# A change to a kernel

A Trainium2 kernel in Tile for eight cores. Each change is traced through the code before it is run; then its result is given, and at the end why.

## The inputs

From the reference program:

~~~python
D_MODEL = 1024
BATCH = 1
SEQ = 512
DEPTH = 1
D_MIX = D_MODEL
MOBA_HEADS = 8
MOBA_HEAD_DIM = 64
D_MOBA = MOBA_HEADS * MOBA_HEAD_DIM
GMLP_GROUPS = 8
GMLP_GROUP_DIM = 64
D_GMLP = GMLP_GROUPS * GMLP_GROUP_DIM
D_IN_PROJ = 3 * D_MOBA + 2 * D_GMLP
MOBA_BLOCK = 256
MOBA_TOPK = 3
Q_CHUNK = 128
GMLP_CHUNK = 128
NUM_BUCKETS = 32
REL_MAX_DISTANCE = 128
D_FF = -(-(8 * D_MODEL) // (3 * 256)) * 256
EPS = 1e-6
NEG = -1e9
kernel_name = 'hybrid_moba_chunked_gmlp_block'
_drawn_inputs = setup_float32
def setup_float32(seed: int = 0) -> dict:
    key = jax.random.key(0)
    ks = jax.random.split(key, 16)
    def nrm(k, shape, scale):
        return jax.random.normal(k, shape, jnp.float32) * scale
    return {
        'x': nrm(ks[0], (BATCH, SEQ, D_MODEL), 1.0),
        'rel_bias': nrm(ks[1], (NUM_BUCKETS, MOBA_HEADS), 0.3),
        'norm_mix': 1.0 + nrm(ks[2], (DEPTH, D_MODEL), 0.05),
        'w_in': nrm(ks[3], (DEPTH, D_MODEL, D_IN_PROJ), D_MODEL ** -0.5),
        'gmlp_ln_g': 1.0 + nrm(ks[4], (DEPTH, D_GMLP), 0.05),
        'gmlp_ln_b': nrm(ks[5], (DEPTH, D_GMLP), 0.02),
        'w_spatial': nrm(ks[6], (DEPTH, GMLP_GROUPS, GMLP_CHUNK, GMLP_CHUNK), GMLP_CHUNK ** -0.5),
        'b_spatial': 1.0 + nrm(ks[7], (DEPTH, GMLP_GROUPS, GMLP_CHUNK), 0.1),
        'out_norm_b': 1.0 + nrm(ks[8], (DEPTH, D_MOBA), 0.05),
        'out_norm_a': 1.0 + nrm(ks[9], (DEPTH, D_GMLP), 0.05),
        'w_out': nrm(ks[10], (DEPTH, D_MIX, D_MODEL), D_MIX ** -0.5),
        'norm_ffn': 1.0 + nrm(ks[11], (DEPTH, D_MODEL), 0.05),
        'w_gate': nrm(ks[12], (DEPTH, D_MODEL, D_FF), D_MODEL ** -0.5),
        'w_up': nrm(ks[13], (DEPTH, D_MODEL, D_FF), D_MODEL ** -0.5),
        'w_down': nrm(ks[14], (DEPTH, D_FF, D_MODEL), D_FF ** -0.5),
        'norm_final': 1.0 + nrm(ks[15], (D_MODEL,), 0.05),
    }
def setup_float32(seed=0):
    import zlib
    import numpy as np
    out = dict(_drawn_inputs(seed))
    spreads = {}
    factors = {'gmlp_ln_g': 3.917, 'gmlp_ln_b': 21.745}
    for name, (base, spread) in spreads.items():
        noise = np.random.default_rng([zlib.crc32(name.encode()), seed]).standard_normal(out[name].shape)
        drawn = base * np.exp(spread * noise) if base else spread * noise
        out[name] = __import__('jax').numpy.asarray(drawn.astype(out[name].dtype))
    for name, factor in factors.items():
        out[name] = (out[name] * factor).astype(out[name].dtype)
    return out
def setup_inputs():
    return {k: jnp.asarray(v).astype(jnp.bfloat16) for k, v in setup_float32(0).items()}
~~~

## The kernel

This version passes the check below.

~~~python
import math
from contextlib import ExitStack
import ml_dtypes
import numpy as np
import concourse.bass as bass
from concourse import mybir
from concourse.kernels.custom_comms.mesh import (
    tile_mesh_allgather_device,
    tile_mesh_alltoall_device,
)
ALU = mybir.AluOpType
ACT = mybir.ActivationFunctionType
AX = mybir.AxisListType
BF = mybir.dt.bfloat16
F32 = mybir.dt.float32
GROUPS = [list(range(8))]
ALL = ("core_a", "core_b", "hbm")
EPS = 1e-6
NEG = -1e9
def input_shard_spec():
    return {
        "rel_bias": (None, ALL),
        "gmlp_ln_g": (None, ALL),
        "gmlp_ln_b": (None, ALL),
        "w_spatial": (None, ALL, None, None),
        "b_spatial": (None, ALL, None),
        "w_gate": (None, None, ALL),
        "w_up": (None, None, ALL),
        "w_down": (None, ALL, None),
    }
def bucket_onehot():
    w = np.arange(640)
    dist = 511 - w
    n = np.maximum(dist, 0)
    nf = np.maximum(n, 16).astype(np.float32)
    large = 16 + (
        np.log(nf / np.float32(16)) / np.float32(math.log(128 / 16)) * np.float32(16)
    ).astype(np.int32)
    bucket = np.where(n < 16, n, np.minimum(large, 31))
    oh = np.zeros((33, 640), np.float32)
    oh[bucket, w] = 1.0
    oh[:, dist < 0] = 0.0
    oh[32, dist < 0] = NEG
    return oh.astype(ml_dtypes.bfloat16)
def const_bf16():
    c = np.zeros((128, 386), np.float32)
    p = np.arange(128)
    c[p, p] = 1.0
    c[p, 128 + 127 - p] = 1.0
    c[:, 256:384] = p[None, :] >= p[:, None]
    c[:64, 384] = 1.0 / 512
    c[64:, 385] = 1.0 / 512
    return c.astype(ml_dtypes.bfloat16)
def const_f32():
    p = np.arange(128)
    c = np.zeros((128, 160), np.float32)
    c[:, :128] = (p[:, None] % 32 == p[None, :] % 32) / 1024.0
    c[:, 128:] = (p[:, None] % 32 == np.arange(32)[None, :]) / 4.0
    return c
MT = [(0, 128), (128, 128), (256, 96)]
EXPSET = "exp_and_others"
def kernel(tc, ins, outs):
    nc = tc.nc
    out = outs[0]
    x = ins["x"][0]
    onehot_d = nc.inline_tensor(bucket_onehot(), name="bucket_onehot")
    cbf_d = nc.inline_tensor(const_bf16(), name="const_bf")
    cf_d = nc.inline_tensor(const_f32(), name="const_f")
    E = mybir.EngineType
    with ExitStack() as es:
        sb = es.enter_context(tc.sbuf_pool(name="sb", bufs=1))
        pp = es.enter_context(tc.psum_pool(name="pp", bufs=7))
        ps1 = es.enter_context(tc.psum_pool(name="ps1", bufs=1))
        es.enter_context(
            tc.manual_schedule(engines={E.PE, E.Activation, E.DVE, E.SP})
        )
        misc = ps1.tile([128, 512], F32, name="misc")
        def T(shape, dt, name):
            return sb.tile(shape, dt, name=name)
        def bank(name):
            return pp.tile([128, 512], F32, name=name, tag="bank")
        def small(name):
            return misc[:, 0:256]
        def mm(o, l, r, start=True, stop=True, **kw):
            nc.tensor.matmul(o, l, r, start=start, stop=stop, **kw)
        q2 = nc.scalar
        gq = nc.gpsimd
        xt = [T([128, 1024], BF, f"xt{i}") for i in range(4)]
        w_sb = T([128, 8, 320], BF, "w_sb")
        wv = ins["w_in"][0].rearrange("(k p) (c h j) -> p k c h j", p=128, c=5, h=8)
        def load_x(i):
            return (q2 if i < 2 else nc.sync).dma_start(out=xt[i][:], in_=x[128 * i : 128 * i + 128, :])
        load_x(0)
        cbf = T([128, 386], BF, "cbf")
        q2.dma_start(out=cbf[:, 0:128], in_=cbf_d[:, 0:128])
        load_x(1)
        nc.scalar.preload_act_table(ACT.Gelu_apprx_tanh)
        ident, anti, triu = cbf[:, 0:128], cbf[:, 128:256], cbf[:, 256:384]
        sel = cbf[:, 384:386]
        grows = T([8, 128], BF, "grows")
        gq.dma_start(out=grows[:], in_=ins["norm_mix"][0].rearrange("(k p) -> k p", p=128))
        tblc = T([33, 1], BF, "tblc")
        oh = T([33, 640], BF, "oh")
        gq.dma_start(out=tblc[0:32, :], in_=ins["rel_bias"][:, :])
        pid = nc.sync.partition_id()
        nc.sync.dma_start(out=oh[:], in_=onehot_d[:, :])
        def load_w(slot, c):
            nc.sync.dma_start(
                out=w_sb[:, :, 64 * slot : 64 * slot + 64],
                in_=wv[:, :, c, bass.ds(pid, 1), :].rearrange("p k o j -> p k (o j)"),
            )
        xr = [T([128, 256], BF, f"xr{h}") for h in range(2)]
        late = []
        DEPTH = 3
        def load_late(o, i):
            d = nc.sync.dma_start(out=o, in_=i)
            late.append(d.ins)
            if len(late) > DEPTH:
                tc.add_manual_dep(
                    d.ins, late[-1 - DEPTH].name,
                    mybir.DependencyInfo(mybir.DependencyClass.Sync, mybir.DependencyReason.DATA),
                    reason="bound the loads in flight",
                )
        rb = T([128, 5], BF, "rb")
        toep = T([128, 512], BF, "toep")
        dr = es.enter_context(tc.tile_pool(name="dr", bufs=1, space=bass.MemoryType.DRAM))
        rb_d = dr.tile([1, 640], BF, name="rb_d")
        def store_bias():
            nc.sync.dma_start(out=rb_d[:].rearrange("o (b p) -> p (o b)", p=128), in_=rb[:])
        def load_toep():
            src = rb_d[:]
            nc.sync.dma_start(out=toep[:], in_=bass.AP(src.tensor, src.offset, [[1, 128], [1, 512]]))
        growf = T([8, 128], BF, "growf")
        gfT = T([128, 8], F32, "gfT")
        gfin = T([128, 256], BF, "gfin")
        wo = T([128, 8, 1024], BF, "wo")
        wov = ins["w_out"][0].rearrange("(h r d) n -> h d r n", h=2, r=8)
        wg = T([128, 8, 352], BF, "wg")
        wu = T([128, 8, 352], BF, "wu")
        wd = T([128, 3, 1024], BF, "wd")
        def load_xr_piece(h, j):
            nc.sync.dma_start(
                out=xr[h][32 * j : 32 * j + 32, :],
                in_=x[bass.ds(pid * 32 + 256 * h, 32), 256 * j : 256 * j + 256],
            )
        def load_gain_piece(t, src, j):
            nc.sync.dma_start(
                out=t[32 * j : 32 * j + 32, :],
                in_=src[256 * j : 256 * j + 256].unsqueeze(0).broadcast_to([32, 256]),
            )
        def load_rest():
            wos = [
                (wo[64 * hh : 64 * hh + 64, r0 : r0 + 2, :], wov[hh, :, r0 : r0 + 2, :])
                for r0 in range(0, 8, 2)
                for hh in range(2)
            ]
            for n, (o, i) in enumerate(wos):
                load_late(o, i)
                load_small(1 if small_loads else 0)
                if n % 2:
                    load_xr_piece(0, n // 2)
            for k0 in range(0, 8, 4):
                for t, nm in ((wg, "w_gate"), (wu, "w_up")):
                    load_late(
                        t[:, k0 : k0 + 4, :],
                        ins[nm][0].rearrange("(k p) n -> p k n", p=128)[:, k0 : k0 + 4, :],
                    )
            for m, (o, sz) in enumerate(MT):
                load_late(wd[0:sz, m, :], ins["w_down"][0, o : o + sz, :])
                load_xr_piece(1, m)
            load_xr_piece(1, 3)
            for j in range(4):
                load_gain_piece(gfin, ins["norm_final"], j)
        wsp = T([128, 128], BF, "wsp")
        bsp = T([1, 128], BF, "bsp")
        lnb = T([1, 64], BF, "lnb")
        lng = T([128, 64], BF, "lng")
        growo = T([8, 128], BF, "growo")
        cf = T([128, 160], F32, "cf")
        pair, selt = cf[:, 0:128], cf[:, 128:160]
        small_loads = [
            (cbf[:, 128:386], cbf_d[:, 128:386]),
            (wsp[:], ins["w_spatial"][0, 0]),
            (cf[:], cf_d[:, :]),
        ]
        def load_small(n):
            for _ in range(n):
                o, i = small_loads.pop(0)
                nc.sync.dma_start(out=o, in_=i)
        for o, i in (
            (lnb[:], ins["gmlp_ln_b"][0:1, :]),
            (bsp[:], ins["b_spatial"][0]),
            (lng[:], ins["gmlp_ln_g"][0:1, :].broadcast_to([128, 64])),
            (growo[:, 0:64], ins["out_norm_b"][0].rearrange("(k p) -> k p", p=64)),
            (growo[:, 64:128], ins["out_norm_a"][0].rearrange("(k p) -> k p", p=64)),
            (growf[:], ins["norm_ffn"][0].rearrange("(k p) -> k p", p=128)),
        ):
            first = gq.dma_start(out=o, in_=i)
        for stream in ("s0", "s1", "y0", "y1", "h00", "h01", "h10", "h11", "z00", "z01", "z10", "z11", "o0", "o1"):
            tc.hold_ready_signals(GROUPS, first.ins, stream=stream)
        zero = T([128, 256], BF, "zero")
        nc.vector.memset(zero[:], 0.0)
        nhalf = T([128, 2], F32, "nhalf")
        nc.vector.memset(nhalf[:], -0.5)
        ones1 = T([1, 64], BF, "ones1")
        nc.vector.memset(ones1[:], 1.0)
        onec = T([128, 1], BF, "onec")
        nc.vector.memset(onec[:], 1.0)
        ones = T([128, 128], BF, "ones")
        nc.vector.memset(ones[:], 1.0)
        nc.vector.memset(tblc[32:33, :], 1.0)
        v_sb = T([128, 4, 64], BF, "v_sb")
        def warm(n):
            ps = bank("warm")
            for _ in range(n):
                mm(ps[0:1, 0:256], zero[:, 0:1], zero[:])
        def rsqrt_pool(name, src, n):
            t = T([128, n], F32, f"{name}_t")
            nc.vector.tensor_scalar(t[:], src, EPS, None, ALU.add)
            r = T([128, n], F32, f"{name}_r")
            nc.gpsimd.tensor_tensor(r[:], t[:], nhalf[:, 0:n], ALU.pow)
            return r
        kT = T([64, 512], BF, "kT")
        gT = T([128, 8], F32, "gT")
        goT = T([128, 8], F32, "goT")
        st = [
            {"ms": T([128, 2], F32, f"ms{h}")} for h in range(2)
        ]
        def rel_bias_mm():
            bps = st[0]["bps"] = bank("bias")
            for b in range(5):
                mm(bps[:, b : b + 1], oh[:, 128 * b : 128 * b + 128], tblc[:])
        def mix_gain_mm():
            mm(misc[:, 8:16], grows[:], ident[0:8, 0:8])
        def bias_gain_out():
            nc.vector.tensor_copy(rb[:], misc[:, 0:5])
            nc.vector.tensor_copy(gT[:], misc[:, 8:16])
        def sq_act(i):
            junk = T([128, 1024], BF, f"junka{i}")
            nc.scalar.activation(
                junk[:], xt[i][:], ACT.Square, scale=1.0 / 32, accum_out=st[i // 2]["ms"][:, i % 2 : i % 2 + 1]
            )
        def sq_dve(i):
            junk = T([128, 1024], BF, f"junkb{i}")
            nc.vector.scalar_tensor_tensor(
                junk[:], xt[i][:], 1.0 / 1024, xt[i][:],
                ALU.mult, ALU.mult, accum_out=st[i // 2]["ms"][:, i % 2 : i % 2 + 1],
            )
        def x_rstd(h):
            s = st[h]
            s["rs"] = T([128, 2], F32, f"rs{h}")
            me = s["me"] = T([128, 2], F32, f"me{h}")
            nc.vector.tensor_scalar(me[:], s["ms"][:], EPS, None, ALU.add)
            nc.gpsimd.tensor_tensor(s["rs"][:], me[:], nhalf[:], ALU.pow)
        def x_diag(h):
            s = st[h]
            s["dg"] = T([128, 2, 128], BF, f"dg{h}")
            for c in range(2):
                (nc.vector, nc.gpsimd)[h].tensor_scalar(
                    s["dg"][:, c, :], ident, s["rs"][:, c : c + 1], None, ALU.mult
                )
        def x_bcast(h):
            s = st[h]
            s["ps_rbc"] = bank(f"ps_rbc{h}")
            for c in range(2):
                mm(s["ps_rbc"][:, 128 * c : 128 * c + 128], ones[:], s["dg"][:, c, :])
        def x_bcast_out(h):
            s = st[h]
            s["rbc"] = T([128, 256], BF, f"rbc{h}")
            nc.scalar.copy(s["rbc"][:], s["ps_rbc"][:, 0:256])
        def transposes(h, c):
            if c == 0:
                st[h]["hT"] = T([128, 8, 256], BF, f"hT{h}")
            for kh in range(2):
                ps = st[h][f"ps_t{c}{kh}"] = bank(f"ps_t{h}{c}{kh}")
                for k in range(4):
                    kk = 4 * kh + k
                    mm(ps[:, 128 * k : 128 * k + 128], xt[2 * h + c][:, 128 * kk : 128 * kk + 128], ident)
        def transposes_out(h, c, kh, on_act):
            hT = st[h]["hT"]
            psv = st[h][f"ps_t{c}{kh}"][:].rearrange("p (k t) -> p k t", k=4)
            if on_act:
                for k in range(4):
                    kk = 4 * kh + k
                    nc.scalar.activation(
                        hT[:, kk, 128 * c : 128 * c + 128], psv[:, k, :], ACT.Copy, scale=gT[:, kk : kk + 1]
                    )
            else:
                nc.vector.tensor_tensor(
                    hT[:, 4 * kh : 4 * kh + 4, 128 * c : 128 * c + 128], psv,
                    gT[:, 4 * kh : 4 * kh + 4].unsqueeze(2).broadcast_to([128, 4, 128]), ALU.mult,
                )
        KO = (0, 1, 2, 3, 4, 5, 6, 7)
        def proj_tok(h, name, o):
            hT = st[h]["hT"]
            ps = bank(f"ps_{name}{h}")
            for c in range(2):
                for n, k in enumerate(KO):
                    mm(ps[:, 64 * c : 64 * c + 64], hT[:, k, 128 * c : 128 * c + 128], w_sb[:, k, o : o + 64],
                       n == 0, n == 7)
            st[h]["ps_" + name] = ps
        def proj_u(h):
            hT = st[h]["hT"]
            ps = bank(f"ps_u{h}")
            for n, k in enumerate(KO):
                mm(ps[64:128, 0:256], w_sb[:, k, 128:192], hT[:, k, :], n == 0, n == 7, tile_position=(0, 64))
            st[h]["ps_u"] = ps
        def proj_qk(h):
            hT = st[h]["hT"]
            ps = bank(f"ps_qk{h}")
            for n, k in enumerate(KO):
                mm(ps[:, 0:256], w_sb[:, k, 0:128], hT[:, k, :], n == 0, n == 7)
            st[h]["ps_qk"] = ps
        def ln_stats(h):
            s = st[h]
            gz2 = T([128, 2, 64], F32, f"gz2{h}")
            for c in range(2):
                nc.vector.scalar_tensor_tensor(
                    gz2[:, c, :], s["gz"][:, c, :], 1.0 / 512, s["gz"][:, c, :], ALU.mult, ALU.mult,
                    accum_out=s["stt"][:, 2 + c : 3 + c],
                )
            sta = s["sta"] = T([128, 8, 4], F32, f"lnsta{h}")
            tile_mesh_allgather_device(
                tc, sta[:], s["stt"][:], "R p f -> S p R f", replica_groups=GROUPS, stream=f"s{h}"
            )
        def z_out(h):
            s = st[h]
            s["gz"] = T([128, 2, 64], F32, f"gz{h}")
            s["stt"] = T([128, 4], F32, f"lnst{h}")
            for c in range(2):
                nc.scalar.activation(
                    s["gz"][:, c, :], s["ps_z"][:, 64 * c : 64 * c + 64], ACT.Gelu_apprx_tanh,
                    scale=s["rs"][:, c : c + 1], accum_out=s["stt"][:, c : c + 1],
                )
        def u_scale(h):
            s = st[h]
            s["us"] = T([128, 256], F32, f"us{h}")
            nc.vector.tensor_tensor(
                s["us"][64:128, :], s["ps_u"][64:128, 0:256], s["rbc"][64:128, :], ALU.mult
            )
        def u_out(h):
            s = st[h]
            s["uT"] = T([128, 256], BF, f"uT{h}")
            nc.scalar.activation(s["uT"][64:128, :], s["us"][64:128, :], ACT.Gelu_apprx_tanh)
        GC = math.sqrt(2 / math.pi)
        GQ = math.sqrt(0.044715)
        class gelu_tanh_z:
            def __init__(self, h):
                self.s = st[h]
                self.x = self.s["ps_z"][:, 0:128]
                self.t = T([128, 128], F32, f"gezt{h}")
                self.k = T([128, 4], F32, f"gezk{h}")
                s = self.s
                s["gz"] = T([128, 2, 64], F32, f"gz{h}")
                s["stt"] = T([128, 4], F32, f"lnst{h}")
                s["eps"] = T([128, 2], F32, f"lneps{h}")
            def scales(self):
                s = self.s
                nc.vector.tensor_scalar(self.k[:, 0:2], s["rs"][:], GQ, None, ALU.mult)
                nc.vector.tensor_scalar(self.k[:, 2:4], s["rs"][:], GC, None, ALU.mult)
                nc.vector.tensor_scalar(s["eps"][:], s["me"][:], 4 * EPS, None, ALU.mult)
            def a(self):
                for c in range(2):
                    o = slice(64 * c, 64 * c + 64)
                    nc.scalar.activation(self.t[:, o], self.x[:, o], ACT.Square, scale=self.k[:, c : c + 1])
            def b(self):
                nc.vector.scalar_tensor_tensor(self.t[:], self.t[:], 1.0, self.x, ALU.add, ALU.mult)
            def c(self):
                for c in range(2):
                    o = slice(64 * c, 64 * c + 64)
                    nc.scalar.activation(self.t[:, o], self.t[:, o], ACT.Tanh, scale=self.k[:, 2 + c : 3 + c])
            def d(self):
                s = self.s
                for c in range(2):
                    o = slice(64 * c, 64 * c + 64)
                    nc.vector.scalar_tensor_tensor(
                        s["gz"][:, c, :], self.t[:, o], 1.0, self.x[:, o], ALU.add, ALU.mult,
                        accum_out=s["stt"][:, c : c + 1],
                    )
        class gelu_tanh_u:
            def __init__(self, h):
                self.s = st[h]
                self.x = self.s["us"][64:128, :]
                self.t = T([128, 256], F32, f"geut{h}")
            def a(self):
                nc.scalar.activation(self.t[64:128, :], self.x, ACT.Square, scale=GQ)
            def b(self):
                t = self.t[64:128, :]
                nc.vector.scalar_tensor_tensor(t, t, 1.0, self.x, ALU.add, ALU.mult)
            def c(self):
                t = self.t[64:128, :]
                nc.scalar.activation(t, t, ACT.Tanh, scale=GC)
            def d(self):
                u = self.s["uT"] = T([128, 256], F32, "uT1")
                nc.vector.scalar_tensor_tensor(u[64:128, :], self.t[64:128, :], 1.0, self.x, ALU.add, ALU.mult)
        def qk_out(h):
            s = st[h]
            qT = s["qT"] = T([64, 256], BF, f"qT{h}")
            nc.vector.scalar_tensor_tensor(
                qT[:], s["ps_qk"][0:64, 0:256], 0.125, s["rbc"][0:64, :], ALU.mult, ALU.mult
            )
            nc.vector.tensor_tensor(
                kT[:, 256 * h : 256 * h + 256], s["ps_qk"][64:128, 0:256], s["rbc"][64:128, :], ALU.mult
            )
        def v_out(h):
            s = st[h]
            for c in range(2):
                o, i, r = v_sb[:, 2 * h + c, :], s["ps_v"][:, 64 * c : 64 * c + 64], s["rs"][:, c : c + 1]
                if h == 0:
                    nc.vector.tensor_scalar(o, i, r, None, ALU.mult)
                else:
                    nc.scalar.activation(o, i, ACT.Copy, scale=r)
        def scores(h, c):
            s = st[h]
            i = 2 * h + c
            n = 128 * (i + 1)
            ps = bank(f"ps_s{i}")[:, 0:n]
            mm(ps, anti, toep[:, 512 - n : 512], True, False)
            mm(ps, s["qT"][:, 128 * c : 128 * c + 128], kT[:, 0:n], False, True)
            s[f"ps_s{c}"] = ps
        def softmax(h, c):
            s = st[h]
            i = 2 * h + c
            n = 128 * (i + 1)
            nm = T([128, 1], F32, f"nm{i}")
            nc.vector.tensor_reduce(nm[:], s[f"ps_s{c}"], AX.X, ALU.max, negate=True)
            P = T([128, n], BF, f"P{i}")
            sm = T([128, 1], F32, f"sm{i}")
            nc.scalar.activation(P[:], s[f"ps_s{c}"], ACT.Exp, bias=nm[:], accum_out=sm[:])
            s[f"P{c}"], s[f"sm{c}"] = P, sm
        def p_diag(h, c):
            s = st[h]
            i = 2 * h + c
            rs = T([128, 1], F32, f"rsm{i}")
            nc.vector.reciprocal(rs[:], s[f"sm{c}"][:])
            dg = T([128, 128], BF, f"dgp{i}")
            nc.vector.tensor_scalar(dg[:], ident, rs[:], None, ALU.mult)
            s[f"dgp{c}"] = dg
        def p_trans(h, c):
            s = st[h]
            i = 2 * h + c
            n = 128 * (i + 1)
            ps_p = bank(f"ps_p{i}")[:, 0:n]
            for b in range(i + 1):
                mm(ps_p[:, 128 * b : 128 * b + 128], s[f"P{c}"][:, 128 * b : 128 * b + 128], s[f"dgp{c}"][:])
            s[f"ps_p{c}"] = ps_p
        def p_out(h, c, copy):
            n = 128 * (2 * h + c + 1)
            st[h][f"PT{c}"] = T([128, n], BF, f"PT{2 * h + c}")
            copy(st[h][f"PT{c}"][:], st[h][f"ps_p{c}"])
        def pv(h, c):
            s = st[h]
            i = 2 * h + c
            if c == 0:
                s["ps_y"] = bank(f"ps_y{h}")
            for b in range(i + 1):
                mm(s["ps_y"][0:64, 128 * c : 128 * c + 128], v_sb[:, b, :],
                   s[f"PT{c}"][:, 128 * b : 128 * b + 128], b == 0, b == i)
        def y_out(h, copy):
            s = st[h]
            yv = s["ysend"][:].rearrange("p s t -> p (s t)")
            copy(yv[0:64, :], s["ps_y"][0:64, 0:256])
        def gmlp_center(h):
            s = st[h]
            mv = T([128, 4], F32, f"mv{h}")
            nc.vector.tensor_reduce(mv[:], s["sta"][:].rearrange("p r f -> p f r"), AX.X, ALU.add)
            m2 = T([128, 2], F32, f"m2{h}")
            nc.vector.scalar_tensor_tensor(
                m2[:], mv[:, 0:2], 1.0 / (512 * 512), mv[:, 0:2], ALU.mult, ALU.mult
            )
            mu = T([128, 2], F32, f"mu{h}")
            nc.vector.tensor_scalar(mu[:], mv[:, 0:2], 1.0 / 512, None, ALU.mult)
            var = T([128, 2], F32, f"var{h}")
            for c in range(2):
                nc.vector.scalar_tensor_tensor(
                    var[:, c : c + 1], mv[:, 2 + c : 3 + c], m2[:, c : c + 1], m2[:, c : c + 1],
                    ALU.max, ALU.subtract,
                )
            s.update(mu=mu, var=var)
        def gmlp_rstd(h):
            s = st[h]
            if h == 0:
                s["rstd"] = rsqrt_pool("rstd0", s["var"][:], 2)
            else:
                nc.vector.tensor_tensor(s["var"][:], s["var"][:], s["eps"][:], ALU.add)
                s["rstd"] = T([128, 2], F32, "rstd1")
                nc.gpsimd.tensor_tensor(s["rstd"][:], s["var"][:], nhalf[:], ALU.pow)
        def gmlp_zb(h):
            s = st[h]
            mu = s["mu"]
            zb = T([128, 2, 64], BF, f"zb{h}")
            for c in range(2):
                nc.vector.scalar_tensor_tensor(
                    zb[:, c, :], s["gz"][:, c, :], mu[:, c : c + 1], lng[:], ALU.subtract, ALU.mult
                )
            s["zb"] = zb
        def gmlp_scale(h):
            s = st[h]
            s["wr"] = T([128, 2, 128], BF, f"wr{h}")
            for c in range(2):
                nc.vector.tensor_scalar(s["wr"][:, c, :], wspT[:], s["rstd"][:, c : c + 1], None, ALU.mult)
        def gmlp_mix(h):
            s = st[h]
            s["ysend"] = T([128, 8, 32], BF, f"ysend{h}")
            for c in range(2):
                o = misc[64:128, 256 + 128 * c : 384 + 128 * c]
                mm(o, lnb[:], rsum[:], True, False, tile_position=(0, 64))
                mm(o, ones1[:], bsp[:], False, False, tile_position=(0, 64))
                mm(o, s["zb"][:, c, :], s["wr"][:, c, :], False, True, tile_position=(0, 64))
        def gmlp_out(h):
            s = st[h]
            yv = s["ysend"][:].rearrange("p s t -> p (s t)")
            if h == 0:
                nc.vector.tensor_tensor(yv[64:128, :], s["uT"][64:128, :], misc[64:128, 256:512], ALU.mult)
            else:
                nc.vector.scalar_tensor_tensor(
                    yv[64:128, :], s["uT"][64:128, :], 0.5, misc[64:128, 256:512], ALU.mult, ALU.mult
                )
        def send_y(h):
            s = st[h]
            Y = T([128, 8, 32], BF, f"Y{h}")
            tile_mesh_alltoall_device(tc, Y[:], s["ysend"][:], replica_groups=GROUPS, stream=f"y{h}")
            s["Y"] = Y
        def outproj_in(h):
            s = st[h]
            Y = s["Y"]
            Yg = T([128, 8, 32], BF, f"Yg{h}")
            nc.vector.tensor_tensor(
                Yg[:], Y[:], goT[:].unsqueeze(2).broadcast_to([128, 8, 32]), ALU.mult
            )
            sq = T([128, 8, 32], BF, f"sq{h}")
            nc.scalar.activation(sq[:], Y[:], ACT.Square)
            s.update(Yg=Yg, sq=sq)
        def outproj_norm(h):
            for r in range(8):
                for j in range(4):
                    mm(misc[32 * j : 32 * j + 32, 0:2], st[h]["sq"][:, r, :], sel, r == 0, r == 7,
                       tile_position=(0, 32 * j))
        def outproj_mm(h):
            s = st[h]
            s["psb"] = bank(f"psb{h}")
            s["psa"] = bank(f"psa{h}")
            for r in range(8):
                for j in range(4):
                    for hh, ps in ((0, s["psb"]), (1, s["psa"])):
                        mm(
                            ps[32 * j : 32 * j + 32, 0:256], s["Yg"][64 * hh : 64 * hh + 64, r, :],
                            wo[64 * hh : 64 * hh + 64, r, 256 * j : 256 * j + 256],
                            r == 0, r == 7, tile_position=(64 * hh, 32 * j),
                        )
        def x1_rab(h):
            s = st[h]
            s["rab"] = rsqrt_pool(f"rab{h}", misc[:, 0:2], 2)
        def x1_a(h):
            s = st[h]
            rab = s["rab"]
            t = T([128, 256], F32, f"x1t{h}")
            nc.vector.scalar_tensor_tensor(t[:], s["psb"][:, 0:256], rab[:, 0:1], xr[h][:], ALU.mult, ALU.add)
            x1b = T([128, 256], BF, f"x1b{h}")
            nc.vector.scalar_tensor_tensor(x1b[:], s["psa"][:, 0:256], rab[:, 1:2], t[:], ALU.mult, ALU.add)
            junk = T([128, 256], BF, f"junkx{h}")
            s1 = T([128, 1], F32, f"s1{h}")
            nc.scalar.activation(junk[:], x1b[:], ACT.Square, accum_out=s1[:])
            s.update(x1t=t, x1b=x1b, s1=s1)
        def x1_full(h):
            s = st[h]
            x1 = T([128, 256], F32, f"x1{h}")
            nc.vector.scalar_tensor_tensor(
                x1[:], s["psa"][:, 0:256], s["rab"][:, 1:2], s["x1t"][:], ALU.mult, ALU.add
            )
            s["x1"] = x1
        def x1_stat(h):
            s = st[h]
            mm(misc[:, 8:9], pair, s["s1"][:])
            s["r2"] = rsqrt_pool(f"r2{h}", misc[:, 8:9], 1)
        def x1_spread(h):
            s = st[h]
            s["ps_r2"] = bank(f"ps_r2{h}")
            mm(s["ps_r2"][:, 0:32], s["r2"][:].broadcast_to([128, 128]), selt)
        def x1_diag(h):
            s = st[h]
            s["dgx"] = T([128, 128], BF, f"dgx{h}")
            nc.vector.tensor_scalar(s["dgx"][:], ident, s["r2"][:], None, ALU.mult)
        def x1_trans(h):
            s = st[h]
            s["ps_h"] = bank(f"ps_h{h}")
            for c in range(2):
                mm(s["ps_h"][:, 128 * c : 128 * c + 128], s["x1b"][:, 128 * c : 128 * c + 128],
                   ident if h == 0 else s["dgx"][:])
        def h2_gain(h):
            s = st[h]
            s["h2"] = [T([128, 4, 32], BF, f"h2{h}{g}") for g in range(2)]
            if h == 0:
                s["hg"] = [T([128, 4, 32], BF, f"hg{h}{g}") for g in range(2)]
            for g in range(2):
                o = (s["hg"] if h == 0 else s["h2"])[g]
                nc.vector.tensor_tensor(
                    o[:].rearrange("p (j c) t -> p c j t", c=2),
                    s["ps_h"][:, 0:256].rearrange("p (c j t) -> p c j t", c=2, j=4)[:, :, 2 * g : 2 * g + 2, :],
                    gfT[:].rearrange("p (j c) -> p c j", c=2)[:, :, 2 * g : 2 * g + 2]
                    .unsqueeze(3).broadcast_to([128, 2, 2, 32]),
                    ALU.mult,
                )
        def h2_out(h):
            s = st[h]
            s["H2"] = []
            for g in range(2):
                h2 = s["h2"][g]
                if h == 0:
                    nc.vector.tensor_tensor(
                        h2[:], s["hg"][g][:], s["ps_r2"][:, 0:32].unsqueeze(1).broadcast_to([128, 4, 32]), ALU.mult
                    )
                H2 = T([128, 8, 128], BF, f"H2{h}{g}")
                tile_mesh_allgather_device(
                    tc, H2[:], h2[:].rearrange("p k t -> p (k t)"), "R p f -> S p R f",
                    replica_groups=GROUPS, stream=f"h{h}{g}",
                )
                s["H2"].append(H2[:].rearrange("p r (k t) -> p k r t", k=4))
        def gu_mm(h, m, gi):
            s = st[h]
            o, sz = MT[m]
            if gi == 0:
                s["ps_gu"] = bank(f"ps_gu{h}{m}")
            for k in range(8):
                mm(s["ps_gu"][0:sz, 256 * gi : 256 * gi + 256], (wg, wu)[gi][:, k, o : o + sz], s["H2"][k // 4][:, k % 4],
                   k == 0, k == 7)
        def gu_out(h, m):
            s = st[h]
            o, sz = MT[m]
            if m == 0:
                s["f"] = T([128, 3, 256], BF, f"f{h}")
            a = T([128, 256], F32, f"a{h}{m}")
            nc.scalar.activation(a[0:sz, :], s["ps_gu"][0:sz, 0:256], ACT.Silu)
            nc.vector.tensor_tensor(s["f"][0:sz, m, :], a[0:sz, :], s["ps_gu"][0:sz, 256:512], ALU.mult)
        def gate_up(h, m):
            gu_mm(h, m, 0)
            gu_mm(h, m, 1)
            gu_out(h, m)
        def down(h, half):
            s = st[h]
            zs = T([128, 8, 4, 32], BF, f"zs{h}{half}")
            for d2 in range(2):
                ps = bank(f"ps_d{h}{half}{d2}")
                for dd in range(2):
                    dt = 4 * half + 2 * d2 + dd
                    for m, (o, sz) in enumerate(MT):
                        mm(ps[:, 256 * dd : 256 * dd + 256], wd[0:sz, m, 128 * dt : 128 * dt + 128],
                           s["f"][0:sz, m, :], m == 0, m == 2)
                src = ps[:].rearrange("p (d s t) -> p d s t", d=2, s=8)
                dst = zs[:, :, 2 * d2 : 2 * d2 + 2, :].rearrange("p s d t -> p d s t")
                if d2 == 0:
                    nc.scalar.copy(dst, src)
                else:
                    nc.vector.tensor_copy(dst, src)
            Z = T([128, 8, 128], BF, f"Z{h}{half}")
            tile_mesh_alltoall_device(
                tc, Z[:], zs[:].rearrange("p s d t -> p s (d t)"), replica_groups=GROUPS,
                stream=f"z{h}{half}",
            )
            s[f"Z{half}"] = Z
        def sum_z(h, half):
            s = st[h]
            if half == 0:
                s["ps_x"] = bank(f"ps_x{h}")
            Z = s[f"Z{half}"]
            for c in range(2):
                for r in range(8):
                    for jj in range(2):
                        j = 2 * half + jj
                        dl = 2 * jj + c
                        mm(
                            s["ps_x"][32 * j : 32 * j + 32, 128 * c : 128 * c + 128],
                            Z[:, r, 32 * dl : 32 * dl + 32], ident,
                            r == 0, r == 7, tile_position=(0, 32 * j),
                        )
        def final(h):
            s = st[h]
            x2 = T([128, 256], F32, f"x2{h}")
            nc.vector.tensor_tensor(x2[:], s["ps_x"][:, 0:256], s["x1"][:], ALU.add)
            junk = T([128, 256], BF, f"junkf{h}")
            s2 = T([128, 1], F32, f"s2{h}")
            nc.scalar.activation(junk[:], x2[:], ACT.Square, accum_out=s2[:])
            ps2 = small(f"ps_f{h}")
            mm(ps2[:, 0:1], pair, s2[:])
            r3 = rsqrt_pool(f"r3{h}", ps2[:, 0:1], 1)
            o = T([128, 256], BF, f"o{h}")
            nc.vector.scalar_tensor_tensor(o[:], x2[:], r3[:], gfin[:], ALU.mult, ALU.mult)
            O = T([128, 8, 256], BF, f"O{h}")
            tile_mesh_allgather_device(
                tc, O[:], o[:], "R p f -> S p R f", replica_groups=GROUPS, stream=f"o{h}"
            )
            ov = out[0, 256 * h : 256 * h + 256, :].rearrange("(r t) n -> t r n", r=8)
            for j in range(4):
                nc.sync.dma_start(
                    out=ov[:, :, 256 * j : 256 * j + 256], in_=O[32 * j : 32 * j + 32, :, :]
                )
        dcopy, acopy = nc.vector.tensor_copy, nc.scalar.copy
        load_w(4, 4)
        load_w(2, 3)
        load_w(0, 0)
        warm(13)
        mix_gain_mm()
        transposes(0, 0)
        rel_bias_mm()
        sq_act(0)
        nc.scalar.copy(rb[:], st[0]["bps"][:, 0:5])
        store_bias()
        load_x(2)
        load_w(1, 1)
        load_toep()
        load_w(3, 2)
        load_small(2)
        load_x(3)
        load_rest()
        nc.vector.tensor_copy(gT[:], misc[:, 8:16])
        transposes(0, 1)
        sq_act(1)
        transposes_out(0, 0, 0, False)
        transposes_out(0, 0, 1, False)
        transposes_out(0, 1, 0, False)
        x_rstd(0)
        transposes_out(0, 1, 1, False)
        warm(8)
        proj_tok(0, "z", 256)
        x_diag(0)
        z_out(0)
        x_bcast(0)
        x_bcast_out(0)
        ln_stats(0)
        proj_u(0)
        sq_act(2)
        u_scale(0)
        u_out(0)
        nc.scalar.preload_act_table_set(EXPSET)
        proj_qk(0)
        proj_tok(0, "v", 192)
        qk_out(0)
        wspT = T([128, 128], BF, "wspT")
        rsum = T([1, 128], BF, "rsum")
        gmlp_center(0)
        gmlp_rstd(0)
        scores(0, 0)
        scores(0, 1)
        mm(misc[:, 16:144], wsp[:], ident)
        softmax(0, 0)
        softmax(0, 1)
        nc.vector.tensor_tensor(wspT[:], misc[:, 16:144], triu, ALU.mult)
        mm(misc[0:1, 144:272], onec[:], wspT[:])
        mm(misc[:, 272:280], growo[:], ident[0:8, 0:8])
        mm(misc[:, 280:288], growf[:], ident[0:8, 0:8])
        transposes(1, 0)
        v_out(0)
        p_diag(0, 0)
        p_diag(0, 1)
        p_trans(0, 0)
        p_trans(0, 1)
        nc.vector.tensor_copy(rsum[:], misc[0:1, 144:272])
        nc.vector.tensor_copy(goT[:], misc[:, 272:280])
        nc.vector.tensor_copy(gfT[:], misc[:, 280:288])
        gmlp_zb(0)
        gmlp_scale(0)
        p_out(0, 0, acopy)
        p_out(0, 1, acopy)
        gmlp_mix(0)
        pv(0, 0)
        pv(0, 1)
        gmlp_out(0)
        y_out(0, acopy)
        send_y(0)
        transposes(1, 1)
        transposes_out(1, 0, 0, False)
        transposes_out(1, 0, 1, True)
        transposes_out(1, 1, 0, False)
        transposes_out(1, 1, 1, False)
        warm(3)
        proj_tok(1, "z", 256)
        outproj_in(0)
        outproj_norm(0)
        sq_act(3)
        x1_rab(0)
        outproj_mm(0)
        x_rstd(1)
        x_diag(1)
        proj_u(1)
        gz = gelu_tanh_z(1)
        gz.scales()
        x1_a(0)
        x1_trans(0)
        x1_stat(0)
        gz.a()
        h2_gain(0)
        gz.b()
        gz.c()
        x_bcast(1)
        x_bcast_out(1)
        proj_qk(1)
        x1_spread(0)
        h2_out(0)
        proj_tok(1, "v", 192)
        gz.d()
        ln_stats(1)
        qk_out(1)
        scores(1, 0)
        scores(1, 1)
        v_out(1)
        softmax(1, 0)
        softmax(1, 1)
        u_scale(1)
        gu = gelu_tanh_u(1)
        gu.a()
        gu.b()
        gu.c()
        p_diag(1, 0)
        p_diag(1, 1)
        nc.scalar.preload_act_table(ACT.Silu)
        gmlp_center(1)
        gmlp_rstd(1)
        gu.d()
        gmlp_zb(1)
        gmlp_scale(1)
        gu_mm(0, 0, 0)
        p_trans(1, 0)
        p_trans(1, 1)
        p_out(1, 0, dcopy)
        p_out(1, 1, acopy)
        gu_mm(0, 0, 1)
        gu_out(0, 0)
        pv(1, 0)
        pv(1, 1)
        gmlp_mix(1)
        y_out(1, acopy)
        gmlp_out(1)
        send_y(1)
        x1_full(0)
        gate_up(0, 1)
        gu_mm(0, 2, 0)
        outproj_in(1)
        outproj_norm(1)
        x1_rab(1)
        outproj_mm(1)
        gu_mm(0, 2, 1)
        x1_a(1)
        gu_out(0, 2)
        x1_stat(1)
        x1_diag(1)
        x1_full(1)
        down(0, 0)
        x1_trans(1)
        h2_gain(1)
        h2_out(1)
        down(0, 1)
        for m in range(3):
            gate_up(1, m)
        sum_z(0, 0)
        sum_z(0, 1)
        final(0)
        down(1, 0)
        down(1, 1)
        sum_z(1, 0)
        sum_z(1, 1)
        final(1)
~~~

## The check

Each version is built for the chip and then run in the instruction-level simulator with its race detector on. The run must end, and the outputs must be finite and agree with the reference within bounds. A version can fail by a data race, a semaphore race, a deadlock, NaN or inf, wrong values, a read of memory that it has not written, or a refusal by the build. The simulator fills memory that was never written with NaN and refuses most reads of bytes that still belong to an earlier tile. Tile gives a tile its slot at its first write; tiles of one tag take their slots in the order in which the code first writes them, while other ready work may be reordered; a deadlock over slots is found when the kernel is built. The race detector takes semaphore waits and drains, with what follows from them, as order. Queue order serves between TensorE's matmuls and transposes, except in the row-tile case below; on another engine it does not order a compute instruction's write after an earlier compute instruction's read, whatever the distance. It also counts as data races, when nothing orders them, two engines on one PSUM bank and 32-partition quadrant, reads included; two matmuls from different row tiles of one tiling mode into one bank and quadrant; and two Pool instructions in which different Q7 cores both read or both write the same 16 partitions, the cores being counted from each operand's start partition. A wait on an engine's compute instruction covers its earlier compute instructions. Most reads of SBUF or PSUM bytes last written under another tensor's name are refused, padding included.

## Change 1, to the kernel above

~~~diff
--- before.py
+++ after.py
@@ -196,12 +196,14 @@
             (growf[:], ins["norm_ffn"][0].rearrange("(k p) -> k p", p=128)),
         ):
             first = gq.dma_start(out=o, in_=i)
-        for stream in ("s0", "s1", "y0", "y1", "h00", "h01", "h10", "h11", "z00", "z01", "z10", "z11", "o0", "o1"):
+        for stream in ("s0", "s1", "y0", "y1", "h00", "h01", "h10", "h11", "z00", "z01", "z10", "z11", "o00", "o01", "o10", "o11"):
             tc.hold_ready_signals(GROUPS, first.ins, stream=stream)
         zero = T([128, 256], BF, "zero")
         nc.vector.memset(zero[:], 0.0)
         nhalf = T([128, 2], F32, "nhalf")
         nc.vector.memset(nhalf[:], -0.5)
+        epst = T([128, 1], F32, "epst")
+        nc.vector.memset(epst[:], EPS)
         ones1 = T([1, 64], BF, "ones1")
         nc.vector.memset(ones1[:], 1.0)
         onec = T([128, 1], BF, "onec")
@@ -620,9 +622,9 @@
             s = st[h]
             o, sz = MT[m]
             if gi == 0:
-                s["ps_gu"] = bank(f"ps_gu{h}{m}")
+                s[f"ps_gu{m}"] = bank(f"ps_gu{h}{m}")
             for k in range(8):
-                mm(s["ps_gu"][0:sz, 256 * gi : 256 * gi + 256], (wg, wu)[gi][:, k, o : o + sz], s["H2"][k // 4][:, k % 4],
+                mm(s[f"ps_gu{m}"][0:sz, 256 * gi : 256 * gi + 256], (wg, wu)[gi][:, k, o : o + sz], s["H2"][k // 4][:, k % 4],
                    k == 0, k == 7)
         def gu_out(h, m):
             s = st[h]
@@ -630,70 +632,81 @@
             if m == 0:
                 s["f"] = T([128, 3, 256], BF, f"f{h}")
             a = T([128, 256], F32, f"a{h}{m}")
-            nc.scalar.activation(a[0:sz, :], s["ps_gu"][0:sz, 0:256], ACT.Silu)
-            nc.vector.tensor_tensor(s["f"][0:sz, m, :], a[0:sz, :], s["ps_gu"][0:sz, 256:512], ALU.mult)
+            nc.scalar.activation(a[0:sz, :], s[f"ps_gu{m}"][0:sz, 0:256], ACT.Silu)
+            nc.vector.tensor_tensor(s["f"][0:sz, m, :], a[0:sz, :], s[f"ps_gu{m}"][0:sz, 256:512], ALU.mult)
         def gate_up(h, m):
             gu_mm(h, m, 0)
             gu_mm(h, m, 1)
             gu_out(h, m)
-        def down(h, half):
-            s = st[h]
-            zs = T([128, 8, 4, 32], BF, f"zs{h}{half}")
-            for d2 in range(2):
-                ps = bank(f"ps_d{h}{half}{d2}")
-                for dd in range(2):
-                    dt = 4 * half + 2 * d2 + dd
+        def down(h, c, fine=False):
+            s = st[h]
+            zs = T([128, 8, 4, 32], BF, f"zs{h}{c}")
+            per = 1 if fine else 2
+            for n in range(4 // per):
+                ps = bank(f"ps_d{h}{c}{n}")
+                for d in range(per):
+                    dt = 2 * (n * per + d) + c
                     for m, (o, sz) in enumerate(MT):
-                        mm(ps[:, 256 * dd : 256 * dd + 256], wd[0:sz, m, 128 * dt : 128 * dt + 128],
+                        mm(ps[:, 256 * d : 256 * d + 256], wd[0:sz, m, 128 * dt : 128 * dt + 128],
                            s["f"][0:sz, m, :], m == 0, m == 2)
-                src = ps[:].rearrange("p (d s t) -> p d s t", d=2, s=8)
-                dst = zs[:, :, 2 * d2 : 2 * d2 + 2, :].rearrange("p s d t -> p d s t")
-                if d2 == 0:
-                    nc.scalar.copy(dst, src)
-                else:
-                    nc.vector.tensor_copy(dst, src)
-            Z = T([128, 8, 128], BF, f"Z{h}{half}")
+                (nc.scalar.copy if n % 2 == 0 else nc.vector.tensor_copy)(
+                    zs[:, :, n * per : n * per + per, :].rearrange("p s d t -> p d s t"),
+                    ps[:, 0 : 256 * per].rearrange("p (d s t) -> p d s t", d=per, s=8),
+                )
+            Z = T([128, 8, 128], BF, f"Z{h}{c}")
             tile_mesh_alltoall_device(
                 tc, Z[:], zs[:].rearrange("p s d t -> p s (d t)"), replica_groups=GROUPS,
-                stream=f"z{h}{half}",
-            )
-            s[f"Z{half}"] = Z
-        def sum_z(h, half):
-            s = st[h]
-            if half == 0:
-                s["ps_x"] = bank(f"ps_x{h}")
-            Z = s[f"Z{half}"]
-            for c in range(2):
-                for r in range(8):
-                    for jj in range(2):
-                        j = 2 * half + jj
-                        dl = 2 * jj + c
-                        mm(
-                            s["ps_x"][32 * j : 32 * j + 32, 128 * c : 128 * c + 128],
-                            Z[:, r, 32 * dl : 32 * dl + 32], ident,
-                            r == 0, r == 7, tile_position=(0, 32 * j),
-                        )
-        def final(h):
-            s = st[h]
-            x2 = T([128, 256], F32, f"x2{h}")
-            nc.vector.tensor_tensor(x2[:], s["ps_x"][:, 0:256], s["x1"][:], ALU.add)
-            junk = T([128, 256], BF, f"junkf{h}")
-            s2 = T([128, 1], F32, f"s2{h}")
-            nc.scalar.activation(junk[:], x2[:], ACT.Square, accum_out=s2[:])
-            ps2 = small(f"ps_f{h}")
-            mm(ps2[:, 0:1], pair, s2[:])
-            r3 = rsqrt_pool(f"r3{h}", ps2[:, 0:1], 1)
+                stream=f"z{h}{c}",
+            )
+            s[f"Z{c}"] = Z
+        def sum_z(h, c):
+            s = st[h]
+            ps = s[f"ps_x{c}"] = bank(f"ps_x{h}{c}")
+            Z = s[f"Z{c}"]
+            for r in range(8):
+                for j in range(4):
+                    mm(ps[32 * j : 32 * j + 32, 0:128], Z[:, r, 32 * j : 32 * j + 32], ident,
+                       r == 0, r == 7, tile_position=(0, 32 * j))
+        def final_x(h, c):
+            s = st[h]
+            if c == 0:
+                s["x2"] = T([128, 256], F32, f"x2{h}")
+                s["s2"] = T([128, 2], F32, f"s2{h}")
+                s["junk2"] = T([128, 256], BF, f"junkf{h}")
+                s["xg"] = T([128, 256], F32, f"xg{h}")
+            o = slice(128 * c, 128 * c + 128)
+            nc.vector.tensor_tensor(s["x2"][:, o], s[f"ps_x{c}"][:, 0:128], s["x1"][:, o], ALU.add)
+            nc.scalar.activation(
+                s["junk2"][:, o], s["x2"][:, o], ACT.Square, accum_out=s["s2"][:, c : c + 1]
+            )
+            nc.vector.tensor_tensor(s["xg"][:, o], s["x2"][:, o], gfin[:, o], ALU.mult)
+        def final_stat(h):
+            s = st[h]
+            ps = bank(f"ps_f{h}")
+            for c in range(2):
+                mm(ps[:, 0:1], pair, s["s2"][:, c : c + 1], c == 0, c == 1)
+            s["ps_f"] = ps
+            if h == 0:
+                s["r3"] = rsqrt_pool(f"r3{h}", ps[:, 0:1], 1)
+            else:
+                s["r3"] = T([128, 1], F32, f"r3{h}")
+                nc.scalar.activation(s["r3"][:], ps[:, 0:1], ACT.Abs_reciprocal_sqrt, bias=epst[:])
+        def final_out(h):
+            s = st[h]
             o = T([128, 256], BF, f"o{h}")
-            nc.vector.scalar_tensor_tensor(o[:], x2[:], r3[:], gfin[:], ALU.mult, ALU.mult)
+            nc.scalar.activation(o[:, 0:128], s["xg"][:, 0:128], ACT.Copy, scale=s["r3"][:])
+            nc.vector.tensor_scalar(o[:, 128:256], s["xg"][:, 128:256], s["r3"][:], None, ALU.mult)
             O = T([128, 8, 256], BF, f"O{h}")
-            tile_mesh_allgather_device(
-                tc, O[:], o[:], "R p f -> S p R f", replica_groups=GROUPS, stream=f"o{h}"
-            )
             ov = out[0, 256 * h : 256 * h + 256, :].rearrange("(r t) n -> t r n", r=8)
-            for j in range(4):
-                nc.sync.dma_start(
-                    out=ov[:, :, 256 * j : 256 * j + 256], in_=O[32 * j : 32 * j + 32, :, :]
-                )
+            for g in range(2):
+                p = slice(64 * g, 64 * g + 64)
+                tile_mesh_allgather_device(
+                    tc, O[p], o[p], "R p f -> S p R f", replica_groups=GROUPS, stream=f"o{h}{g}"
+                )
+                for j in (2 * g, 2 * g + 1):
+                    nc.sync.dma_start(
+                        out=ov[:, :, 256 * j : 256 * j + 256], in_=O[32 * j : 32 * j + 32, :, :]
+                    )
         dcopy, acopy = nc.vector.tensor_copy, nc.scalar.copy
         load_w(4, 4)
         load_w(2, 3)
@@ -705,8 +718,8 @@
         sq_act(0)
         nc.scalar.copy(rb[:], st[0]["bps"][:, 0:5])
         store_bias()
+        load_w(1, 1)
         load_x(2)
-        load_w(1, 1)
         load_toep()
         load_w(3, 2)
         load_small(2)
@@ -728,7 +741,6 @@
         x_bcast_out(0)
         ln_stats(0)
         proj_u(0)
-        sq_act(2)
         u_scale(0)
         u_out(0)
         nc.scalar.preload_act_table_set(EXPSET)
@@ -738,27 +750,27 @@
         wspT = T([128, 128], BF, "wspT")
         rsum = T([1, 128], BF, "rsum")
         gmlp_center(0)
-        gmlp_rstd(0)
         scores(0, 0)
         scores(0, 1)
         mm(misc[:, 16:144], wsp[:], ident)
         softmax(0, 0)
         softmax(0, 1)
+        gmlp_rstd(0)
         nc.vector.tensor_tensor(wspT[:], misc[:, 16:144], triu, ALU.mult)
         mm(misc[0:1, 144:272], onec[:], wspT[:])
         mm(misc[:, 272:280], growo[:], ident[0:8, 0:8])
         mm(misc[:, 280:288], growf[:], ident[0:8, 0:8])
-        transposes(1, 0)
-        v_out(0)
         p_diag(0, 0)
+        gmlp_zb(0)
         p_diag(0, 1)
         p_trans(0, 0)
+        transposes(1, 0)
         p_trans(0, 1)
         nc.vector.tensor_copy(rsum[:], misc[0:1, 144:272])
+        gmlp_scale(0)
+        v_out(0)
         nc.vector.tensor_copy(goT[:], misc[:, 272:280])
         nc.vector.tensor_copy(gfT[:], misc[:, 280:288])
-        gmlp_zb(0)
-        gmlp_scale(0)
         p_out(0, 0, acopy)
         p_out(0, 1, acopy)
         gmlp_mix(0)
@@ -767,6 +779,7 @@
         gmlp_out(0)
         y_out(0, acopy)
         send_y(0)
+        sq_act(2)
         transposes(1, 1)
         transposes_out(1, 0, 0, False)
         transposes_out(1, 0, 1, True)
@@ -782,9 +795,9 @@
         x_rstd(1)
         x_diag(1)
         proj_u(1)
+        x1_a(0)
         gz = gelu_tanh_z(1)
         gz.scales()
-        x1_a(0)
         x1_trans(0)
         x1_stat(0)
         gz.a()
@@ -804,35 +817,37 @@
         scores(1, 1)
         v_out(1)
         softmax(1, 0)
+        u_scale(1)
         softmax(1, 1)
-        u_scale(1)
         gu = gelu_tanh_u(1)
         gu.a()
+        p_diag(1, 0)
+        gmlp_center(1)
+        gmlp_rstd(1)
+        p_diag(1, 1)
         gu.b()
         gu.c()
-        p_diag(1, 0)
-        p_diag(1, 1)
         nc.scalar.preload_act_table(ACT.Silu)
-        gmlp_center(1)
-        gmlp_rstd(1)
-        gu.d()
         gmlp_zb(1)
         gmlp_scale(1)
         gu_mm(0, 0, 0)
         p_trans(1, 0)
+        gu_mm(0, 0, 1)
         p_trans(1, 1)
         p_out(1, 0, dcopy)
         p_out(1, 1, acopy)
-        gu_mm(0, 0, 1)
-        gu_out(0, 0)
+        gu.d()
+        gu_mm(0, 1, 0)
+        gmlp_mix(1)
         pv(1, 0)
         pv(1, 1)
-        gmlp_mix(1)
+        gmlp_out(1)
         y_out(1, acopy)
-        gmlp_out(1)
         send_y(1)
+        gu_out(0, 0)
         x1_full(0)
-        gate_up(0, 1)
+        gu_mm(0, 1, 1)
+        gu_out(0, 1)
         gu_mm(0, 2, 0)
         outproj_in(1)
         outproj_norm(1)
@@ -849,13 +864,21 @@
         h2_gain(1)
         h2_out(1)
         down(0, 1)
-        for m in range(3):
-            gate_up(1, m)
+        gate_up(1, 0)
         sum_z(0, 0)
+        final_x(0, 0)
+        gate_up(1, 1)
         sum_z(0, 1)
-        final(0)
+        final_x(0, 1)
+        gate_up(1, 2)
+        nc.scalar.preload_act_table(ACT.Abs_reciprocal_sqrt)
+        final_stat(0)
         down(1, 0)
-        down(1, 1)
+        final_out(0)
+        down(1, 1, True)
         sum_z(1, 0)
+        final_x(1, 0)
         sum_z(1, 1)
-        final(1)
+        final_x(1, 1)
+        final_stat(1)
+        final_out(1)
~~~

### Trace

1. The diff, hunk by hunk.
- Stream names: `"o0", "o1"` become `"o00" .. "o11"`, 14 names to 16. New `epst` [128,1] F32, memset to EPS.
- `gu_mm`/`gu_out`: the dictionary key becomes `ps_gu{m}`.
- `down(h, c, fine)`: blocks are chosen by parity c; one or two blocks per bank.
- `sum_z(h, c)`: a bank `ps_x{h}{c}` per c, columns 0:128.
- `final` splits into `final_x`, `final_stat`, `final_out`; new `xg`, two-column `s2`; a bank instead of `misc`; for h=1 an ACT `Abs_reciprocal_sqrt`; output gathered in two halves of 64 partitions.
- Schedule: `load_w(1,1)` before `load_x(2)`; `sq_act(2)`, `gmlp_*`, `v_out(0)`, `transposes(1,0)`, `x1_a(0)`, `u_scale(1)`, `gu_*`, `gmlp_mix(1)` move; the tail interleaves `gate_up(1,m)` with `sum_z(0,c)`.

2. Streams. Names used: `f"o{h}{g}"` gives o00, o01, o10, o11; `f"z{h}{c}"` gives z00..z11. All are in the held list, each used once. No increment is shared by name. What a stream costs in semaphores is inside the helper and is not printed.

3. `epst`: the memset on DVE writes all 128 rows before `bias=epst[:]`, the only reader. A [128,1] F32 pointer is a legal ACT bias. Closed.

4. `ps_gu` keys. Could a late `gu_out(0, 0)` read the wrong bank? `gu_mm(0,0,0)` stores `ps_gu0`; `gu_mm(0,1,0)` stores `ps_gu1`; `gu_out(0, 0)` reads `ps_gu0`. The old single key would have been overwritten; the new one is not. `s["f"]` is created at m=0, and `gu_out(0, 0)` precedes `gu_out(0, 1)` and `gu_out(0, 2)`. `gu_mm(0,0,1)` is before `gu_out(0, 0)` and `gu_mm(0,1,1)` before `gu_out(0, 1)`. In each bank, gate fills columns 0:256 to stop before up starts at 256:512. The start of up clears written-bits, not data, so gate survives.

5. `down` indices. `dt = 2 * (n * per + d) + c`, slot j = n*per+d. Coarse c=0: n=0 gives dt 0,2 in slots 0,1; n=1 gives dt 4,6 in slots 2,3. Fine c=1: n=0..3 gives dt 1,3,5,7 in slots 0..3. All four slots of `zs` are written before the alltoall. For per=1 the source is `ps[:, 0:256]`, seen as d=1, s=8, t=32; the destination slice has shape [128,1,8,32]. Shapes match, and the reads stay inside the 256 written columns.

6. `sum_z`: `Z[:, r, 32*j : 32*j+32]` is slot j, block 2j+c, features 256j+128c onward. Output is rows 32j..32j+31, columns 0:128. `final_x` adds `x1[:, 128c : 128c+128]`, whose row group j covers features 256j+128c onward. The old mapping had dt = 4*half + 2*jj + c = 2j+c at column 128c: the same. Does interleaving four j groups in one bank break accumulation? Each j starts at r=0 in its own 32-partition quadrant. The Trainium skill (PSUM page) says a starting matmul clears the bank only on the quadrants it writes, so groups j=0 and j=3 do not disturb each other. All use row position 0 with K=128, so no two row tiles meet.

7. `final_x` and `final_stat`. `x2`, `xg`, `junk2`, `s2` are made at c=0, and each c writes its own columns. For h=0, c=0 runs after `gate_up(1, 0)` and c=1 after `gate_up(1, 1)`; `final_stat(0)` follows both, so both `s2` columns exist. The two `pair` matmuls run start at c=0, stop at c=1, consecutively in their own bank; nothing starts another group there. The sum is that of the old 256-column square. `x1` comes from `x1_full(0)` and `x1_full(1)`, both earlier. `gfin` is fully loaded by the four pieces.

8. h=1 reciprocal root: `activation(..., ACT.Abs_reciprocal_sqrt, bias=epst[:])` computes 1/sqrt(|ps+EPS|), the same as pow -0.5 after adding EPS. Input is PSUM F32, output SBUF. The Trainium skill warns of `Rsqrt` and `Reciprocal` accuracy but does not speak of this function. A bf16 output leaves margin. After `preload_act_table(ACT.Abs_reciprocal_sqrt)` ACT runs only copies, Square, Copy with scale, and this function; the last Silu, in `gate_up(1, 2)`, is before it. Likewise after the Silu preload no Tanh or Exp remains, because `gu.c()` is above it.

9. `final_out`: ACT writes o[:, 0:128], DVE o[:, 128:256]: xg * r3 = x2 * gfin * r3. Each gather reads o[p], all 256 columns, so it depends on both. For g=0, p is 0:64 and stores j=0,1 read rows 0..63; for g=1, 64:128 with j=2,3. Every row read was gathered. `O[p]` is [64,8,256] against `o[p]` [64,256], the same pattern with 64 in place of 128. Whether the helper wants 128 partitions is not printed; its pattern names p freely, and `T([128, 8, 128], ...)` elsewhere does not test it. This remains open at low weight.

10. Bank slots, seven. Could a deferred reader hold too many? Counting tiles whose last access is later in the code:
- At `p_trans(0, 1)`: v0 (`v_out(0)` is later), p0, t100, t101, p1 = 5.
- At `transposes(1, 1)`: t100, t101, t110, t111 = 4.
- At `proj_tok(1, "v")`: z1, psa0, u1, qk1, v1 = 5.
- At `scores(1, 1)`: psa0, u1, v1, s2, s3 = 5.
- At `pv(1, 0)`: psa0, gu00, gu01, y1 = 4, since `p_out` freed p2 and p3.
- At `outproj_mm(1)`: gu02, psb1, psa1 = 3.
- Tail: ps_x and ps_d banks are read right after their writes, at most 3 together.
Never eight, so no slot waits on a later instruction.

11. Moved reads, h=0. `gmlp_zb(0)` needs mu from `gmlp_center(0)` and lng: both earlier. `gmlp_scale(0)` needs wspT, written by the triu product earlier, and rstd from `gmlp_rstd(0)`, earlier. `v_out(0)` precedes `pv(0, 0)`. `gmlp_mix(0)`, which overwrites misc[64:128, 256:512], follows the copies from columns 272:288 into goT and gfT. The overlap is ordered by tracked accesses. `sq_act(2)` is before `x_rstd(1)`, as is `sq_act(3)`.

12. Moved reads, h=1. `gmlp_rstd(1)` needs `s["eps"]` from `gz.scales()` and var: earlier. `gmlp_mix(1)` creates `ysend` before `gmlp_out(1)` and `y_out(1)`; it needs zb and wr, both earlier. `uT` is written by `gu.d()`, above `gmlp_out(1)`. `gu.b` on DVE precedes `gu.c` on ACT. `gz.scales()` after `x1_a(0)` reads rs and me from `x_rstd(1)`. All names exist before use.

13. Cross-engine waits. DVE now reaches `gmlp_center(1)`, which waits for stream s1, before `p_diag(1, 1)`. Does s1 need anything after that on DVE? Its source is `stt`, finished in `ln_stats(1)`, earlier on DVE. Stream y1 is sent after. In the tail, `final_x(0, 0)` waits on Z00, sent by `down(0, 0)`, which is before `gate_up(1, 0)`. `h2_out(1)` is sent before `gate_up(1, 0)`. All cores run one program, so no cycle forms.

14. Queue moves: `load_x(2)` and `load_w(1, 1)` write distinct tiles. `load_toep` still follows `store_bias`. Memory grows by two 1 KiB `xg` tiles and a few bytes.

15. Weighing: no printed line yields a race, unwritten read, wrong index or slot cycle. The riskiest new access is the half gather `O[p]`, closed on the printed side by the matching rows of each store, `in_=O[32 * j : 32 * j + 32, :, :]` with j in (2g, 2g+1). The remaining risks are the helper at 64 partitions and the new activation function. The forecast is a pass.

Verdict before the run: it passes the check (chance of passing: 84 in 100).

### Result

The version passed the check.

## Why change 1 passed

A near version read memory that it had not written, or went out of bounds:

~~~text
concourse.bass_interp.WorkerFailure: Worker process crashed during simulation: 1 (exit code 1), 2 (exit code 1), 3 (exit code 1), 5 (exit code 1), 6 (exit code 1), 7 (exit code 1)
Worker 1 raised RuntimeError: Attempt to read data for psum tensor ps_gu01_827 (id: 38) accessed memory that's uninitialized
(The other workers' errors are in this exception's `raised`, and on stderr.)
~~~

From that version to this one:

~~~diff
--- before.py
+++ after.py
@@ -623,7 +623,7 @@
             o, sz = MT[m]
             if gi == 0:
-                s["ps_gu"] = bank(f"ps_gu{h}{m}")
+                s[f"ps_gu{m}"] = bank(f"ps_gu{h}{m}")
             for k in range(8):
-                mm(s["ps_gu"][0:sz, 256 * gi : 256 * gi + 256], (wg, wu)[gi][:, k, o : o + sz], s["H2"][k // 4][:, k % 4],
+                mm(s[f"ps_gu{m}"][0:sz, 256 * gi : 256 * gi + 256], (wg, wu)[gi][:, k, o : o + sz], s["H2"][k // 4][:, k % 4],
                    k == 0, k == 7)
         def gu_out(h, m):
@@ -633,6 +633,6 @@
                 s["f"] = T([128, 3, 256], BF, f"f{h}")
             a = T([128, 256], F32, f"a{h}{m}")
-            nc.scalar.activation(a[0:sz, :], s["ps_gu"][0:sz, 0:256], ACT.Silu)
-            nc.vector.tensor_tensor(s["f"][0:sz, m, :], a[0:sz, :], s["ps_gu"][0:sz, 256:512], ALU.mult)
+            nc.scalar.activation(a[0:sz, :], s[f"ps_gu{m}"][0:sz, 0:256], ACT.Silu)
+            nc.vector.tensor_tensor(s["f"][0:sz, m, :], a[0:sz, :], s[f"ps_gu{m}"][0:sz, 256:512], ALU.mult)
         def gate_up(h, m):
             gu_mm(h, m, 0)
~~~

The fragile place is the moved `gu_out(0, 0)`. The change puts `gu_mm(0, 1, 0)` ahead of it, so two gate/up banks of h=0 are open at once. `gu_mm` allocates a bank at `gi == 0`, and `gu_out` looks it up by key.

With the per-m key, `gu_out(0, 0)` reads `s[f"ps_gu{m}"]` for m=0. Both halves of that bank are written by then, by `gu_mm(0, 0, 0)` and `gu_mm(0, 0, 1)`.

The near version kept one key, `s["ps_gu"]`. There `gu_mm(0, 1, 0)` rebinds it to `ps_gu01`, of which only columns 0:256 are written before `gu_out(0, 0)`. Its Silu reads written gate columns. Its `tensor_tensor` reads columns 256:512, which `gu_mm(0, 1, 1)` fills only afterwards. The message names `ps_gu01` as uninitialized PSUM; it names no instruction, but the DVE read of 256:512 is the only read of that bank that the code places ahead of the write it needs.

The kernel before the change was safe with one key because every `gu_out` came before the next `gu_mm(..., 0)`.

The deciding rule comes from the code (a Python key rebinding) and the check's rule on unwritten reads, confirmed by the message.

The trace in hindsight. The forecast was right. Step 4 decided it: it named the late `gu_out(0, 0)`, the rebinding and the fix.

Step 9 called the half gather open ("Whether the helper wants 128 partitions is not printed"); the pass settles that for the simulator. Step 8's open point, `Abs_reciprocal_sqrt`, is likewise settled there only; its accuracy on the chip is not run.

Step 10's counts hold on a recount: at `proj_tok(1, "v")` the open banks are z1, psa0, u1, qk1 and v1, because `ps_r20` is read by `h2_out(0)` before that point. 

Steps 2 and 13 rest partly on the unprinted helpers.

To carry over. When a reordering lets a second allocation under one dictionary key happen before the first one's reader, check which tile that reader now gets and which of its columns are written by then.
